# A change to a kernel

A Trainium2 kernel in raw Bass. Each change is traced through the code before it is run; then its result is given, and at the end why.

## The inputs

From the reference program:

~~~python
D_MODEL = 1024
BATCH = 1
SEQ = 256
DEPTH = 2
N_EVEN = (DEPTH + 1) // 2
N_ODD = DEPTH // 2
D_A = D_MODEL // 2
D_B = D_MODEL // 2
CONV_A = 31
CONV_B = 3
D_IN_EVEN = 2 * D_A + 3 * D_B
D_RNN = D_MODEL
RNN_BLOCK = 256
RNN_HEADS = D_RNN // RNN_BLOCK
CONV_C = 4
LRU_C = 8.0
N_EXPERTS = 16
N_EXPERT_GROUPS = 4
EXPERTS_PER_GROUP = N_EXPERTS // N_EXPERT_GROUPS
TOP_K = 2
D_EXPERT = D_MODEL
MOE_BLOCK = 128
LN_EPS = 1e-5
ALPHA = (2.0 * DEPTH) ** 0.25
BETA = (8.0 * DEPTH) ** -0.25
HEAD_DIM = 64
A_HEADS = 4
IDX_HEADS = 8
IDX_DIM = 64
DSA_TOPK_MAX = 256
DSA_IDX_SCALE = (IDX_HEADS ** -0.5) * (IDX_DIM ** -0.5)
B_HEADS = 4
MOBA_BLOCK = 256
MOBA_TOPK = 3
MOBA_Q_CHUNK = 64
C_HEADS = 8
Q_BLOCK = 128
D_FF = 2816
ROPE_THETA = 10000.0
RMS_EPS = 1e-6
A_WIDTH = A_HEADS * HEAD_DIM
B_WIDTH = B_HEADS * HEAD_DIM
C_WIDTH = C_HEADS * HEAD_DIM
MIX_WIDTH = A_WIDTH + B_WIDTH + C_WIDTH
IN_WIDTH = sum(IN_SIZES)
_drawn_inputs = setup_inputs
def setup_inputs(seed=0):
    out = dict(first_inputs(seed))
    for name, value in second_inputs(seed + 1).items():
        if name != "x":
            out[name + "_2"] = value
    return out
def setup_inputs(seed=0):
    import zlib
    import numpy as np
    out = dict(_drawn_inputs(seed))
    spreads = {}
    factors = {'even_a_ln_g': 2.682,
     'even_a_ln_b': 2.754,
     'odd_b_gate_a': 7.209,
     'odd_b_gate_x': 6.414,
     'a_q_norm_2': 6.952,
     'a_k_norm_2': 7.623,
     'b_q_norm_2': 7.714,
     'b_k_norm_2': 7.604,
     'c_q_norm_2': 6.119,
     'c_k_norm_2': 6.311}
    for name, (base, spread) in spreads.items():
        noise = np.random.default_rng([zlib.crc32(name.encode()), seed]).standard_normal(out[name].shape)
        drawn = base * np.exp(spread * noise) if base else spread * noise
        out[name] = __import__('jax').numpy.asarray(drawn.astype(out[name].dtype))
    for name, factor in factors.items():
        out[name] = (out[name] * factor).astype(out[name].dtype)
    return out
~~~

## The kernel

This version passes the check below. Parts that the changes do not touch are left out, as marked.

~~~python
from contextlib import ExitStack
import concourse.bass as bass
from concourse import mybir
ALU = mybir.AluOpType
ACT = mybir.ActivationFunctionType
AX = mybir.AxisListType.X
F32 = mybir.dt.float32
F32R = mybir.dt.float32r
I32 = mybir.dt.int32
P = 128
SEQ = 256
TB = SEQ // P
D = 1024
KC = D // P
SLOT = 2048
RAW_SLOTS = 6
SPLIT_SLOTS = 3
AHEAD = 3
DEPTH = 2
ALPHA = (2.0 * DEPTH) ** 0.25
LN_EPS = 1e-5
RMS_EPS = 1e-6
# ... lines 23 to 33 left out
CAP = 64
# ... lines 35 to 37 left out
MOE_OWN = 6
# ... lines 39 to 44 left out
D_FF = 2816
FF_COLS = 256
FF_GROUPS = D_FF // FF_COLS
FF_CHUNKS = 3 * FF_GROUPS
X_LAYERS = 5
HD = 64
IN_WIDTH = 3792
IN_COLS = 474
IN_GROUPS = IN_WIDTH // IN_COLS
AQ, AK, AV, IQ, IK, IW, BQ, BK, BV, CQ, CK, CV, CF, CG = (
    0, 256, 320, 384, 896, 960, 968, 1224, 1480, 1736, 2248, 2760, 3272, 3280)
NORM_REGIONS = ((AQ, 5), (BQ, 8), (CQ, 16))
NORM_FIRST = (0, 5, 13)
# ... lines 58 to 71 left out
C_ODD_OUT = C_GATES + 2
C_LAYERS = C_ODD_OUT + KC
C_FFN1 = 0
C_MIX_IN = C_FFN1 + FF_CHUNKS
C_MIX_OUT = C_MIX_IN + 2 * IN_GROUPS
C_FFN2 = C_MIX_OUT + KC
LAYER_CHUNKS = C_FFN2 + FF_CHUNKS
# ... lines 79 to 88 left out
        VEC_AT[_name] = _at
        _at += _rows
# ... lines 91 to 97 stand in the diff
        return self + (-n)
    def times(self, m):
        return N(self.base * m, *[(r, k * m) for r, k in self.terms])
# ... lines 101 to 116 left out
def build_program(nc, A, out):
    ctx = ExitStack()
    with ctx:
        base = (nc.sbuf_base + 63) // 64 * 64
        place = [base]
        def at(name, shape, dt=F32):
            cols = 1
            for s in shape[1:]:
                cols *= s
            t = nc.alloc_sbuf_tensor_at(name, shape, dt, offset=place[0])
            place[0] += (cols * 4 + 31) // 32 * 32
            assert place[0] <= nc.sbuf_usable_end, name
            return t
        def sem(name):
            return ctx.enter_context(nc.semaphore(name))
        raw = [at(f"raw{i}", [P, SLOT]) for i in range(RAW_SLOTS)]
        split_base = place[0]
        w_hi = [at(f"w_hi{i}", [P, SLOT], F32R) for i in range(SPLIT_SLOTS)]
        w_lo = [at(f"w_lo{i}", [P, SLOT], F32R) for i in range(SPLIT_SLOTS)]
        x = at("x", [P, TB, D])
        xt_base = place[0]
        xT_hi = at("xT_hi", [P, KC, SEQ], F32R)
        xT_lo = at("xT_lo", [P, KC, SEQ], F32R)
        ident = at("ident", [P, P])
# ... lines 141 to 147 left out
        vecs = at("vecs", [P, VEC_COLS])
# ... lines 149 to 154 left out
        rmeps = at("rmeps", [P, 1])
        onec = at("onec", [P, 1])
# ... lines 157 to 162 stand in the diff
        spt = at("spt", [P, 4, 8])
        head_gain = at("head_gain", [P, 6, HD])
        fb = at("fb", [P, C_HEADS])
        count_i = at("count_i", [P, 1], I32)
# ... lines 167 to 217 left out
        own = [at(f"moe_own{i}", [P, SLOT]) for i in range(MOE_OWN)]
# ... lines 219 to 224 left out
        xn = at("xn", [P, TB, D])
        sg = at("sg", [P, 2, 512])
        hb = at("hb", [P, 512])
        hT_hi = at("hT_hi", [P, 2, 2, SEQ], F32R)
        hT_lo = at("hT_lo", [P, 2, 2, SEQ], F32R)
        place[0] = region
        proj = at("proj", [P, TB, IN_WIDTH])
# ... lines 232 to 253 left out
        QKT_BYTES = 20 * SEQ * 4
        sq = nc.alloc_sbuf_tensor_at("sq", [P, TB, 16 * HD], F32, offset=after_qkt - QKT_BYTES)
        rt_d = nc.alloc_sbuf_tensor_at("rt_d", [P, TB, 9 * HD], F32, offset=after_qkt - QKT_BYTES + 8192)
        rt_p = nc.alloc_sbuf_tensor_at("rt_p", [P, TB, 9 * HD], F32, offset=after_qkt - QKT_BYTES + 12800)
        acc = ctx.enter_context(nc.psum_tensor("acc", [P, 4, 512], F32))
        W = ctx.enter_context(nc.psum_tensor("W", [P, 4, 512], F32))
        landed = [sem(f"landed{i}") for i in range(RAW_SLOTS)]
        hi_ready = sem("hi_ready")
        lo_ready = sem("lo_ready")
        used = sem("used")
# ... lines 264 to 270 left out
        xt_ps, xt_hi_s, xt_lo_s = sem("xt_ps"), sem("xt_hi_s"), sem("xt_lo_s")
        tm_act, tm_dve = sem("tm_act"), sem("tm_dve")
# ... lines 273 to 275 left out
        x_ready = sem("x_ready")
        ev = {n: sem("ev_" + n) for n in ("pad", "sig", "a", "bx", "tp", "tr", "product", "summed", "conv", "back", "mv", "std", "an", "an_ps", "silu", "done")}
        od = {n: sem("od_" + n) for n in ("pad", "tp", "tr", "xc", "hi", "lo", "gates", "ri", "nla", "exp", "m2", "sqrt", "h", "out_hi", "done", "sp", "sp2")}
        rt = {n: sem("rt_" + n) for n in ("logitsT", "logits_sb", "logits", "max", "exp", "chosen", "ranks", "counts", "ready")}
# ... lines 280 to 286 stand in the diff
        ov = [{n: sem(f"ov{i}_" + n) for n in ("landed", "free", "tensor", "scalar", "vector")} for i in range(DEPTH)]
        stored = sem("stored")
        block = ctx.enter_context(nc.Block())
        def slot_of(c):
            return c.base % RAW_SLOTS
        def split_slot(c):
            return c.base % SPLIT_SLOTS
# ... lines 294 to 305 left out
        def ov_done(o, step, k):
# ... lines 307 to 315 stand in the diff
            w = heads * HD
            src = proj[:, :, src_at:src_at + w].rearrange("p b (h d) -> p b h d", d=HD)
# ... lines 318 to 328 left out
        def _(sp):
# ... lines 330 to 340 left out
            def projection(c0, w, groups, n, first=0, after_moe=None):
                for j in range(first, groups):
                    for half in range(2):
                        i = 2 * j + half
                        load(c0 + i, rows(w, 512 * half, 4, n * j, n), (4, n),
                             None if after_moe is None or i >= RAW_SLOTS else (after_moe, i))
            def out_projection(c0, w, order=range(KC)):
                for i, k in enumerate(order):
                    load(c0 + i, rows(w, k * P, 1, 0, D), (1, D))
# ... lines 350 to 370 left out
            def more_rounds(layer, crowd):
                o = ov[layer]
                with crowd:
                    with sp.Fori(0, ROUNDS - 1) as r:
                        with sp.Fori(0, NE) as e:
                            for i, name in enumerate(("moe_w1", "moe_w3", "moe_w2")):
                                w = A[name][layer, bass.ds(e, 1)].rearrange("a k n -> (a k) n")
                                for kc in range(KC):
                                    sp.wait_ge(o["free"], N(KC * i + kc + 1, (r, 24 * NE), (e, 24)).v)
                                    pair = w[256 * (kc // 2):256 * (kc // 2 + 1), :].rearrange("(p k) n -> p k n", k=2)
                                    sp.dma_start(ov_raw, pair[:, kc % 2, :]).then_inc(o["landed"], 16)
            def ffn(c0, l, which):
                wg = A[f"ffn{which}_w_gate_2"][bass.ds(l, 1)].rearrange("a k n -> (a k) n")
                wu = A[f"ffn{which}_w_up_2"][bass.ds(l, 1)].rearrange("a k n -> (a k) n")
                wd = A[f"ffn{which}_w_down_2"][bass.ds(l, 1)].rearrange("a k n -> (a k) n")
                def up(w, c, j):
# ... lines 387 to 393 stand in the diff
                    load(c, src, (2, D))
# ... lines 395 to 398 left out
                for j in range(2):
# ... lines 400 to 405 left out
                    up(wu, c + 1, j + 1)
# ... lines 407 to 414 stand in the diff
                    for t in range(2):
# ... lines 416 to 427 left out
            for i, name in enumerate(("odd_w_gate_a", "odd_w_gate_x")):
                src = A[name].rearrange("a h (c p) j -> p (a h c) j", p=P)
# ... lines 430 to 436 stand in the diff
                w_out = A["w_out_2"][bass.ds(l, 1)].rearrange("a k n -> (a k) n")
# ... lines 438 to 446 stand in the diff
            def load_ln(i):
                which, layer = 1 + i % 2, i // 2
                pool.dma_start(lng[:], A[f"ln{which}_g"][layer].partition_broadcast(P)).then_inc(ln_in, 16)
# ... lines 450 to 496 left out
            layer_norm(0)
# ... lines 498 to 504 stand in the diff
                    pool.dma_start(head_gain[:, i, :], src).then_inc(mx["in"], 16)
                src = A["forget_bias_2"][bass.ds(l, 1)].rearrange("a d -> (a d)").partition_broadcast(P)
                pool.dma_start(fb[:], src).then_inc(mx["in"], 16)
# ... lines 508 to 512 left out
        def _(act):
            s = nc.scalar
            def split(c, cols=SLOT, after_moe=None):
                if after_moe is not None:
                    act.wait_ge(moe_used, MOE_LAYER * (after_moe + 1))
                act.wait_ge(landed[slot_of(c)], landed_count(c).v)
# ... lines 519 to 533 stand in the diff
                    split(c0 + (2 * j + AHEAD), n_after(c0 + (2 * j + AHEAD)))
                    act.wait_ge(used, (c0 + (2 * j + 2)).v)
                    s.activation(dst[:, 0, n * j:n * (j + 1)], W[:, (2 * j) % 4, 0:n], ACT.Copy).then_inc(tm_act, 1)
                    split(c0 + (2 * j + 1 + AHEAD), n_after(c0 + (2 * j + 1 + AHEAD)))
# ... lines 538 to 544 left out
            def layer_norm(i, c_next=None):
# ... lines 546 to 548 left out
                s.activation(std[:], mv[:, :, 1], ACT.Sqrt, bias=lneps[:]).then_inc(ln_std, 1)
# ... lines 550 to 557 stand in the diff
            projection(N(C_EVEN_IN), u_even, EVEN_IN // 512, 512)
# ... lines 559 to 599 left out
            def out_projection(c0):
                for k in range(KC):
                    split(c0 + (k + AHEAD), n_after(c0 + (k + AHEAD)) if k + AHEAD < KC else SLOT)
# ... lines 603 to 641 left out
            def more_rounds(layer):
                o = ov[layer]
                with act.Fori(0, ROUNDS - 1) as r:
                    with act.Fori(0, NE) as e:
                        k = N(0, (r, NE), (e, 1))
                        act.wait_ge(*ov_done(o, "gathered", k))
                        s.activation(xe[0][:, :, 0:CAP], W[:, 3, :].rearrange("p (k t) -> p k t", t=CAP), ACT.Copy).then_inc(o["scalar"], 1)
                        act.wait_ge(*ov_done(o, "turned", k))
                        s.activation(pickT[:], W[:, 2, 0:SEQ], ACT.Copy)
                        s.activation(gslot[:], W[:, 2, SEQ:SEQ + 1], ACT.Copy)
                        act.drain().then_inc(o["scalar"], 1)
                        act.wait_ge(o["free"], (k.times(24) + (KC + 1)).v)
                        s.activation(gated[:], W[:, 0, :], ACT.Silu).then_inc(o["scalar"], 1)
                        act.wait_ge(o["free"], (k.times(24) + (3 * KC + 1)).v)
                        s.activation(Y[:], W[:, 2, :], ACT.Copy, scale=gslot[:]).then_inc(o["scalar"], 1)
# ... lines 657 to 698 left out
            tail(N(C_ODD_OUT), 2)
# ... lines 700 to 716 stand in the diff
                    s.activation(sg[:, parity, :], W[:, 2 * parity, :], ACT.Silu).then_inc(ff["sg"], 1)
                split(c0 + 3)
# ... lines 719 to 727 left out
                for t in range(2):
                    for k in range(3):
                        i = 2 + 3 * (FF_GROUPS - 3 + t) + k
                        if i + AHEAD < FF_CHUNKS or not last:
# ... lines 732 to 747 stand in the diff
                        heads = slice(NORM_FIRST[r], NORM_FIRST[r] + n)
                        if j == NORM_GROUP[r] + 1:
                            act.wait_ge(mx["ss"], (lay.times(3) + (r + 1)).v)
# ... lines 751 to 776 left out
                for u in range(8):
# ... lines 778 to 780 left out
                    for h in range(4):
                        s.activation(Sb[:, u % 2, h, 0:n], Sb[:, u % 2, h, 0:n], ACT.Exp, bias=amax[:, u, h:h + 1],
                                     accum_out=asum[:, u, h:h + 1])
                    act.drain().then_inc(mx["p"], 1)
                    act.wait_ge(mx["t"], (lay.times(8) + (u + 1)).v)
# ... lines 786 to 806 stand in the diff
            v = nc.vector
            def rest(c, cols=SLOT):
                dve.wait_ge(hi_ready, (c + 1).v)
                v.tensor_tensor(w_lo[split_slot(c)][:, 0:cols], raw[slot_of(c)][:, 0:cols],
                                w_hi[split_slot(c)][:, 0:cols].bitcast(F32), ALU.subtract).then_inc(lo_ready, 1)
            def n_after(c):
                for a in (C_EVEN_OUT, C_ODD_OUT):
# ... lines 814 to 831 stand in the diff
                    rest(c0 + (2 * j + AHEAD), n_after(c0 + (2 * j + AHEAD)))
                    dve.wait_ge(used, (c0 + (2 * j + 2)).v)
                    v.tensor_copy(dst[:, 1, n * j:n * (j + 1)], W[:, (2 * j + 1) % 4, 0:n]).then_inc(tm_dve, 1)
                    rest(c0 + (2 * j + 1 + AHEAD), n_after(c0 + (2 * j + 1 + AHEAD)))
# ... lines 836 to 838 left out
            def layer_norm(i, ready, count):
# ... lines 840 to 865 left out
                v.drain()
# ... lines 867 to 872 stand in the diff
            v.memset(rmeps[:], RMS_EPS)
            v.memset(onec[:], 1.0)
# ... lines 875 to 1112 left out
            remainder(1, "out_hi", "done")
            tail(N(C_ODD_OUT), 2)
# ... lines 1115 to 1137 stand in the diff
                    dve.wait_ge(ff["sg"], n.v)
                    v.tensor_tensor(hb[:], W[:, 2 * parity + 1, :], sg[:, parity, :], ALU.mult)
                    v.drain().then_inc(ff["h"], 1)
                    hi, lo = (t[:, parity].rearrange("p a t -> p (a t)") for t in (hT_hi, hT_lo))
# ... lines 1142 to 1155 left out
                for t in range(2):
                    for k in range(3):
                        i = 2 + 3 * (FF_GROUPS - 3 + t) + k
                        if i + AHEAD < FF_CHUNKS or not last:
# ... lines 1160 to 1166 stand in the diff
                def head_sums(r):
                    n = NORM_REGIONS[r][1]
# ... lines 1169 to 1190 left out
                for j in range(IN_GROUPS):
# ... lines 1192 to 1195 left out
                            v.tensor_scalar(head_gain[:, i, :], head_gain[:, i, :], QK_SCALE, None, ALU.mult)
                    for r in range(3):
# ... lines 1198 to 1204 stand in the diff
                        dve.wait_ge(tm_act, N(9 + j, (l, IN_GROUPS)).v)
# ... lines 1206 to 1273 left out
                for u in range(8):
# ... lines 1275 to 1289 left out
                    if u < 6:
                        best_keys(u // 3, *((0, 3), (3, 6), (6, 8))[u % 3])
                        if u % 3 == 2:
# ... lines 1293 to 1317 stand in the diff
            def transposes(call, src, waits, first=None):
                def turn(q, b):
                    for kk in range(2):
                        k = 2 * q + kk
                        last = t.transpose(W[:, q, kk * SEQ + b * P:kk * SEQ + (b + 1) * P], src[:, b, k * P:(k + 1) * P], ident[:])
                    return last
                if first is not None:
                    pe.wait_ge(*first)
                    for q in range(4):
                        turn(q, 0)
                for sm, n in waits:
                    pe.wait_ge(sm, n)
                for q in range(4):
                    if first is None:
                        turn(q, 0)
# ... lines 1333 to 1345 stand in the diff
                        if half == 0 and j >= 2:
                            pe.wait_ge(tm_act, (before + (j - 1)).v)
                            pe.wait_ge(tm_dve, (before + (j - 1)).v)
                        hi, lo = w_hi[split_slot(c)], w_lo[split_slot(c)]
                        for k in range(4):
# ... lines 1351 to 1353 left out
                            for b in range(TB):
                                tok = slice(b * P, (b + 1) * P)
# ... lines 1356 to 1382 stand in the diff
            pe.wait_ge(consts, 1)
# ... lines 1384 to 1566 left out
            for h in range(RNN_HEADS):
                if h % 2 == 0:
                    pe.wait_ge(od["lo"], h // 2 + 1)
                for jc in range(2):
# ... lines 1571 to 1573 left out
                    for part, c in enumerate((ga, gx)):
                        for ic in range(2):
                            cols = slice((2 * h + ic) * 256 + jc * P, (2 * h + ic) * 256 + (jc + 1) * P)
                            last = exact(W[:, i % 4, part * SEQ:(part + 1) * SEQ], w_hi[split_slot(c)][:, cols], w_lo[split_slot(c)][:, cols],
                                         xT_hi[:, 2 * h + ic, :], xT_lo[:, 2 * h + ic, :], ic == 0, ic == 1)
                    last.then_inc(od["gates"], 1)
# ... lines 1580 to 1605 stand in the diff
                    up(c, 2 * (1 - j_par))
                    up(c + 1, 2 * (1 - j_par) + 1)
                    down(c + 2, j_par, n, first, False)
                group(c0 + 2, 0, h0 + 1, True)
                group(c0 + 5, 1, h0 + 2, False)
# ... lines 1611 to 1620 stand in the diff
                        pe.wait_ge(mx["qkd"], (lay + 1).times(2).v)
# ... lines 1622 to 1663 left out
                for u in range(8):
# ... lines 1665 to 1685 left out
                                            start=(kb == 0), stop=(kb == b))
# ... lines 1687 to 1703 stand in the diff
    import numpy as np
# ... lines 1705 to 1709 left out
    for name, a in {**inputs, "rope_cos": cos, "rope_sin": sin}.items():
        a = np.ascontiguousarray(a)
        arrays[f"in_{name}"] = a
        A[name] = nc.dram_tensor(f"in_{name}", a.shape, mybir.dt.from_np(a.dtype), kind="ExternalInput").ap()
# ... lines 1714 to 1717 left out
~~~

## The check

Each version is built for the chip and then run in the instruction-level simulator with its race detector on. The run must end, and the outputs must be finite and agree with the reference within bounds. A version can fail by a data race, a semaphore race, a deadlock, NaN or inf, wrong values, a read of memory that it has not written, or a refusal by the build. The simulator fills memory that was never written with NaN and refuses most reads of bytes that still belong to an earlier tile.

## Change 1, to the kernel above

~~~diff
--- before.py
+++ after.py
@@ -91,7 +91,8 @@
 VEC_COLS = _at
 class N:
     def __init__(self, base, *terms):
-        self.base, self.terms = base, terms
+        self.base = base + sum(r * k for r, k in terms if isinstance(r, int))
+        self.terms = tuple((r, k) for r, k in terms if not isinstance(r, int))
     def __add__(self, n):
         return N(self.base + n, *self.terms)
     def __sub__(self, n):
@@ -157,6 +158,7 @@
         stats = at("stats", [P, TB, 2, 6])
         mv = at("mv", [P, TB, 2])
         std = at("std", [P, TB])
+        squares = at("squares", [P, 4])
         rstd = at("rstd", [P, TB])
         nmr = at("nmr", [P, TB])
         sp8 = at("sp8", [P, 8])
@@ -280,7 +282,7 @@
         me = {n: sem("me_" + n) for n in ("pick", "ga", "xe", "pt", "pte", "sg", "h", "tr", "hT", "y", "sc")}
         moe_landed = [sem(f"moe_landed{i}") for i in range(MOE_SLOTS)]
         moe_used = sem("moe_used")
-        rm = {n: sem("rm_" + n) for n in ("ssa", "ssd", "std", "rs", "xa", "xd")}
+        rm = {n: sem("rm_" + n) for n in ("ssd", "std", "rs", "xa", "xd", "acc0", "x0", "x1a")}
         ff = {n: sem("ff_" + n) for n in ("sg", "h", "hT")}
         mx = {n: sem("mx_" + n) for n in ("in", "sq", "ss", "std", "ng", "qkp", "qkd", "dup", "qkt", "qkta", "qktd", "is", "relu",
                                           "bias", "z", "e", "ln", "nlf", "s", "sb", "p", "t", "te", "o", "at", "x", "cg", "ib")}
@@ -307,9 +309,19 @@
             engine = next(n for n, steps in OV_STEPS.items() if step in steps)
             steps = OV_STEPS[engine]
             return o[engine], (k.times(len(steps)) + (steps.index(step) + 1)).v
-        def crowded(eng, layer, later=0):
+        def crowded(eng, layer):
             eng.wait_ge(rt["ready"], layer + 1)
-            return eng.If(eng.value_load(count_i[0:1, 0:1], min_val=0, max_val=SEQ) > later * SEQ + CAP)
+            return eng.If(eng.value_load(count_i[0:1, 0:1], min_val=0, max_val=SEQ) > CAP)
+        def turned_already(call):
+            if call.base < 4:
+                return 4 * call.base
+            l, i = divmod(call.base - 4, 4)
+            return 16 + 28 * l + (0, 8, 16, 20)[i]
+        def root_count(call):
+            l, i = divmod(call.base, 3)
+            return 5 * l + (1, 3, 4)[i]
+        def turned_block(b, kc):
+            return (W, acc)[b][:, kc // 2, P * (kc % 2):P * (kc % 2 + 1)]
         def vec(name, i):
             return vecs[:, VEC_AT[name] + i:VEC_AT[name] + i + 1]
         def rotate(eng, src_at, dst_at, heads, scratch):
@@ -387,7 +399,7 @@
                     src = w[:, bass.ds(j * FF_COLS, FF_COLS)].rearrange("(k p) n -> p k n", p=P)
                     load(c, src, (KC, FF_COLS))
                 def first_after_moe(i):
-                    if which == 1:
+                    if which == 1 and l == 0:
                         sp.wait_ge(moe_used, raw_freed(1, i))
                 def down(c, j):
                     src = wd[bass.ds(j * FF_COLS, FF_COLS), :].rearrange("(k p) n -> p k n", p=P)
@@ -407,8 +419,8 @@
                     if j == 0:
                         first_after_moe(4)
                     down(c + 2, j)
-                    if j == 0 and which == 1:
-                        more_rounds(1, crowded(sp, 1, l))
+                    if j == 0 and which == 1 and l == 0:
+                        more_rounds(1, crowded(sp, 1))
                     if j == 0:
                         first_after_moe(5)
                 with sp.Fori(1, (FF_GROUPS - 1) // 2) as i:
@@ -430,7 +442,7 @@
                 load(N(C_GATES + i), src, (8, 256))
             out_projection(N(C_ODD_OUT), A["odd_w_out"][0])
             moe(1, C_ODD_OUT + KC, (od["done"], 2))
-            with sp.Fori(0, DEPTH) as l:
+            for l in range(DEPTH):
                 c0 = N(C_LAYERS).plus(l, LAYER_CHUNKS)
                 ffn(c0 + C_FFN1, l, 1)
                 w_in = A["w_in_2"][bass.ds(l, 1)].rearrange("a k n -> (a k) n")
@@ -438,9 +450,12 @@
                 projection(c0 + C_MIX_IN, w_in, IN_GROUPS, IN_COLS)
                 out_projection(c0 + C_MIX_OUT, w_out)
                 ffn(c0 + C_FFN2, l, 2)
+            rows_out = out.rearrange("a (b p) d -> p (a b) d", p=P)
+            sp.wait_ge(rm["x0"], 1 + 3 * DEPTH)
+            sp.dma_start(rows_out[:, 0, :], x[:, 0, :]).then_inc(stored, 16)
             sp.wait_ge(x_ready, X_LAYERS + 3 * DEPTH)
-            sp.dma_start(out.rearrange("a (b p) d -> p (a b) d", p=P), x[:]).then_inc(stored, 16)
-            sp.wait_ge(stored, 16)
+            sp.dma_start(rows_out[:, 1, :], x[:, 1, :]).then_inc(stored, 16)
+            sp.wait_ge(stored, 32)
         @block.gpsimd
         def _(pool):
             g = nc.gpsimd
@@ -498,7 +513,7 @@
             layer_norm(1)
             layer_norm(2)
             layer_norm(3)
-            with pool.Fori(0, DEPTH) as l:
+            for l in range(DEPTH):
                 pool.wait_ge(x_ready, (N(X_LAYERS - 1, (l, 3))).v)
                 for i, name in enumerate(("a_q_norm_2", "a_k_norm_2", "b_q_norm_2", "b_k_norm_2", "c_q_norm_2", "c_k_norm_2")):
                     src = A[name][bass.ds(l, 1)].rearrange("a d -> (a d)").partition_broadcast(P)
@@ -519,15 +534,15 @@
                 if c.terms or c.base >= SPLIT_SLOTS:
                     act.wait_ge(used, (c - (SPLIT_SLOTS - 1)).v)
                 s.activation(w_hi[split_slot(c)][:, 0:cols], raw[slot_of(c)][:, 0:cols], ACT.Copy).then_inc(hi_ready, 1)
-            def transposed(call, gain=None):
+            def transposed(call):
                 for q in range(4):
-                    act.wait_ge(xt_ps, (call.times(4) + (q + 1)).v)
-                    if gain is None:
-                        last = s.activation(xT_hi[:, 2 * q:2 * q + 2, :].rearrange("p a t -> p (a t)"), W[:, q, :], ACT.Copy)
-                    else:
-                        for kk in range(2):
-                            last = s.activation(xT_hi[:, 2 * q + kk, :], W[:, q, kk * SEQ:(kk + 1) * SEQ], ACT.Copy,
-                                                scale=gain(2 * q + kk))
+                    act.wait_ge(xt_ps, turned_already(call) + q + 1)
+                    s.activation(xT_hi[:, 2 * q:2 * q + 2, :].rearrange("p a t -> p (a t)"), W[:, q, :], ACT.Copy).then_inc(xt_hi_s, 1)
+            def turned(call, gain, b, pairs=range(4)):
+                for q in pairs:
+                    act.wait_ge(xt_ps, turned_already(call) + 4 * b + q + 1)
+                    for kc in (2 * q, 2 * q + 1):
+                        last = s.activation(xT_hi[:, kc, b * P:(b + 1) * P], turned_block(b, kc), ACT.Copy, scale=gain(kc))
                     last.then_inc(xt_hi_s, 1)
             def projection(c0, dst, groups, n):
                 for j in range(groups):
@@ -550,8 +565,8 @@
                 act.wait_ge(ln_rs, i + 1)
                 s.activation(x[:, 1, :], x[:, 1, :], ACT.Identity, bias=nmr[:, 1:2], scale=rstd[:, 1:2]).then_inc(ln_x1a, 1)
                 if c_next is not None:
-                    split(N(c_next + 1), after_moe=i // 2)
-                    split(N(c_next + 2), after_moe=i // 2)
+                    for k in range(1, AHEAD - 1 if c_next == C_LAYERS else AHEAD):
+                        split(N(c_next + k), after_moe=i // 2)
             transposed(N(0))
             for c in range(AHEAD):
                 split(N(c))
@@ -700,17 +715,34 @@
             layer_norm(2)
             experts(1)
             layer_norm(3, C_LAYERS)
-            def rms(call):
+            def rms(call, at0, gain):
+                own = slice(0, 512)
+                s.activation(std[:, 0:1], onec[:], ACT.Sqrt)
+                act.wait_ge(rm["x0"], (call + 1).v)
+                s.activation(xn[:, 0, own], x[:, 0, own], ACT.Square, scale=D ** -0.5, accum_out=squares[:, 0:1])
+                act.drain()
+                act.wait_ge(rm["ssd"], at0.times(2).v + 1)
+                s.activation(std[:, 0:1], squares[:, 0:1], ACT.Sqrt, bias=squares[:, 1:2]).then_inc(rm["std"], 1)
+                act.wait_ge(rm["rs"], root_count(call))
+                s.activation(xn[:, 0, :], x[:, 0, :], ACT.Copy, scale=rstd[:, 0:1]).then_inc(rm["xa"], 1)
+                act.wait_ge(rm["x1a"], (call + 1).v)
+                s.activation(xn[:, 1, own], x[:, 1, own], ACT.Square, scale=D ** -0.5, accum_out=squares[:, 2:3])
+                act.drain()
+                xt = N(call.base + call.base // 3 + 4)
+                turned(xt, gain, 0, range(2))
+                act.wait_ge(rm["ssd"], at0.times(2).v + 2)
+                s.activation(std[:, 1:2], squares[:, 2:3], ACT.Sqrt, bias=squares[:, 3:4]).then_inc(rm["std"], 1)
+                turned(xt, gain, 0, range(2, 4))
+                turned(xt, gain, 1)
+            def mean_squares(call):
                 act.wait_ge(x_ready, (call + X_LAYERS).v)
-                s.activation(xn[:, 0, :], x[:, 0, :], ACT.Square, accum_out=std[:, 0:1])
-                act.drain().then_inc(rm["ssa"], 1)
-                act.wait_ge(rm["ssd"], (call + 1).v)
-                s.activation(std[:], std[:], ACT.Sqrt, bias=rmeps[:], scale=1.0 / D).then_inc(rm["std"], 1)
-                act.wait_ge(rm["rs"], (call + 1).v)
-                s.activation(xn[:, 0, :], x[:, 0, :], ACT.Copy, scale=rstd[:, 0:1]).then_inc(rm["xa"], 1)
+                for b in range(TB):
+                    s.activation(sq[:, b, :], x[:, b, :], ACT.Square, scale=D ** -0.5, accum_out=squares[:, b:b + 1])
+                act.drain()
+                s.activation(std[:], squares[:, 0:TB], ACT.Sqrt, bias=rmeps[:]).then_inc(rm["std"], 1)
             def gain_of(name, l):
                 a = VEC_AT[name]
-                return lambda k: vecs[:, bass.ds(l * KC + (a + k), 1)]
+                return lambda k: vecs[:, l * KC + a + k:l * KC + a + k + 1]
             def ffn(c0, last):
                 def silu(parity, consumed):
                     act.wait_ge(used, consumed.v)
@@ -732,16 +764,16 @@
                             split(c0 + (i + AHEAD))
                         if k == 0:
                             silu(1 - t, c0 + (i + 1))
-                if not last:
-                    split(c0 + (FF_CHUNKS - 1 + AHEAD))
             def mixer(l, c0):
                 lay = N(0, (l, 1))
                 c = c0 + C_MIX_IN
                 for j in range(IN_GROUPS):
                     split(c + (2 * j + 3), 4 * IN_COLS if 2 * j + 3 < 16 else D)
                     act.wait_ge(used, (c + (2 * j + 2)).v)
+                    if j == 0:
+                        act.wait_ge(rm["rs"], root_count(N(1, (l, 3))))
                     s.activation(proj[:, 0, IN_COLS * j:IN_COLS * (j + 1)], W[:, (2 * j) % 4, 0:IN_COLS],
-                                 ACT.Copy).then_inc(tm_act, 1)
+                                 ACT.Copy, scale=rstd[:, 0:1]).then_inc(tm_act, 1)
                     split(c + (2 * j + 4), 4 * IN_COLS if 2 * j + 4 < 16 else D)
                     for r in range(3):
                         at0, n = NORM_REGIONS[r]
@@ -786,21 +818,23 @@
                     s.activation(PT[:, :, 0:n], acc[:, 0:b + 1, :].rearrange("p a (h k) -> p (a h) k", k=n),
                                  ACT.Copy).then_inc(mx["te"], 1)
                 transposed(N(6, (l, 4)))
-                for k in range(KC):
+                for k in range(KC - 1):
                     split(c0 + (C_MIX_OUT + k + AHEAD), D if k + AHEAD < KC else SLOT)
-            with act.Fori(0, DEPTH) as l:
+            for l in range(DEPTH):
                 c0 = N(C_LAYERS).plus(l, LAYER_CHUNKS)
-                rms(N(0, (l, 3)))
-                transposed(N(4, (l, 4)), gain_of("ffn1_norm_2", l))
+                rms(N(0, (l, 3)), N(0, (l, 2)), gain_of("ffn1_norm_2", l))
+                split(c0 + (AHEAD - 1))
                 ffn(c0 + C_FFN1, False)
-                rms(N(1, (l, 3)))
-                transposed(N(5, (l, 4)), gain_of("mix_norm_2", l))
+                for b in range(TB):
+                    turned(N(5, (l, 4)), gain_of("mix_norm_2", l), b)
+                split(c0 + (C_FFN1 + FF_CHUNKS - 1 + AHEAD))
+                mean_squares(N(1, (l, 3)))
                 mixer(l, c0)
-                rms(N(2, (l, 3)))
-                transposed(N(7, (l, 4)), gain_of("ffn2_norm_2", l))
+                rms(N(2, (l, 3)), N(1, (l, 2)), gain_of("ffn2_norm_2", l))
+                split(c0 + (C_MIX_OUT + KC - 1 + AHEAD))
                 ffn(c0 + C_FFN2, True)
-                with act.If(l < DEPTH - 1):
-                    for k in range(AHEAD):
+                if l < DEPTH - 1:
+                    for k in range(AHEAD - 1):
                         split(c0 + (LAYER_CHUNKS + k))
         @block.vector
         def _(dve):
@@ -814,18 +848,19 @@
                     if a <= c.base < a + KC:
                         return D
                 return SLOT
-            def transposed(call, gain=None):
+            def transposed(call):
                 for q in range(4):
-                    dve.wait_ge(xt_hi_s, (call.times(4) + (q + 1)).v)
+                    dve.wait_ge(xt_hi_s, turned_already(call) + q + 1)
                     hi = xT_hi[:, 2 * q:2 * q + 2, :].rearrange("p a t -> p (a t)").bitcast(F32)
                     lo = xT_lo[:, 2 * q:2 * q + 2, :].rearrange("p a t -> p (a t)")
-                    if gain is None:
-                        last = v.tensor_tensor(lo, W[:, q, :], hi, ALU.subtract)
-                    else:
-                        for kk in range(2):
-                            cols = slice(kk * SEQ, (kk + 1) * SEQ)
-                            last = v.scalar_tensor_tensor(lo[:, cols], W[:, q, cols], gain(2 * q + kk), hi[:, cols],
-                                                          ALU.mult, ALU.subtract)
+                    v.tensor_tensor(lo, W[:, q, :], hi, ALU.subtract).then_inc(xt_lo_s, 1)
+            def turned(call, gain, b, pairs=range(4)):
+                for q in pairs:
+                    dve.wait_ge(xt_hi_s, turned_already(call) + 4 * b + q + 1)
+                    for kc in (2 * q, 2 * q + 1):
+                        tok = slice(b * P, (b + 1) * P)
+                        last = v.scalar_tensor_tensor(xT_lo[:, kc, tok], turned_block(b, kc), gain(kc), xT_hi[:, kc, tok].bitcast(F32),
+                                                      ALU.mult, ALU.subtract)
                     last.then_inc(xt_lo_s, 1)
             def projection(c0, dst, groups, n):
                 for j in range(groups):
@@ -867,6 +902,9 @@
                 v.tensor_tensor(x[:, 1, 512:], x[:, 1, 512:], lnb[:, 512:], ALU.add)
                 v.drain()
                 dve.wait_ge(ln_x1, i + 1)
+                if i == 3:
+                    dve.sem_inc(rm["x0"], 1)
+                    dve.sem_inc(rm["x1a"], 1)
                 dve.sem_inc(x_ready, 1)
             v.memset(zeros[:].bitcast(F32), 0.0)
             v.memset(lneps[:], LN_EPS)
@@ -1115,23 +1153,41 @@
             layer_norm(2, used, C_ODD_OUT + KC)
             experts(1)
             layer_norm(3, me["sc"], 2 * NE)
-            def rms(call):
-                dve.wait_ge(x_ready, (call + X_LAYERS).v)
-                v.tensor_tensor_reduce(xn[:, 1, :], x[:, 1, :], x[:, 1, :], 1.0, 0.0, ALU.mult, ALU.add, std[:, 1:2])
+            def add_first(call, scale):
+                dve.wait_ge(rm["acc0"], call.v)
+                v.scalar_tensor_tensor(x[:, 0, :], acc[:, 0:2, :].rearrange("p a n -> p (a n)"), scale, x[:, 0, :], ALU.mult, ALU.add)
+                v.drain().then_inc(rm["x0"], 1)
+            def add_second(count, scale):
+                dve.wait_ge(used, count.v)
+                v.scalar_tensor_tensor(x[:, 1, 0:512], acc[:, 2, :], scale, x[:, 1, 0:512], ALU.mult, ALU.add)
+                v.drain().then_inc(rm["x1a"], 1)
+                v.scalar_tensor_tensor(x[:, 1, 512:], acc[:, 3, :], scale, x[:, 1, 512:], ALU.mult, ALU.add)
+                v.drain().then_inc(x_ready, 1)
+            def square_half(b):
+                v.tensor_tensor_reduce(xn[:, b, 512:], x[:, b, 512:], x[:, b, 512:], 1.0 / D, RMS_EPS, ALU.mult, ALU.add,
+                                       squares[:, 2 * b + 1:2 * b + 2])
                 v.drain().then_inc(rm["ssd"], 1)
-                dve.wait_ge(rm["std"], (call + 1).v)
-                v.reciprocal(rstd[:], std[:])
+            def reciprocal_root(count, blocks):
+                dve.wait_ge(rm["std"], count)
+                v.reciprocal(rstd[:, blocks], std[:, blocks])
                 v.drain().then_inc(rm["rs"], 1)
+            def rms(call, gain, second=None):
+                if second is None:
+                    dve.wait_ge(x_ready, (call + X_LAYERS).v)
+                square_half(0)
+                reciprocal_root(root_count(call), slice(0, 1))
+                if second is not None:
+                    second()
+                square_half(1)
+                xt = N(call.base + call.base // 3 + 4)
+                turned(xt, gain, 0, range(1))
+                reciprocal_root(root_count(call) + 1, slice(1, 2))
                 v.tensor_scalar(xn[:, 1, :], x[:, 1, :], rstd[:, 1:2], None, ALU.mult).then_inc(rm["xd"], 1)
-            def add_to_x(count, scale):
-                dve.wait_ge(used, count.v)
-                for b in range(TB):
-                    v.scalar_tensor_tensor(x[:, b, :], acc[:, 2 * b:2 * b + 2, :].rearrange("p a n -> p (a n)"), scale,
-                                           x[:, b, :], ALU.mult, ALU.add)
-                v.drain().then_inc(x_ready, 1)
+                turned(xt, gain, 0, range(1, 4))
+                turned(xt, gain, 1)
             def gain_of(name, l):
                 a = VEC_AT[name]
-                return lambda k: vecs[:, bass.ds(l * KC + (a + k), 1)]
+                return lambda k: vecs[:, l * KC + a + k:l * KC + a + k + 1]
             def ffn(c0, sg0, last):
                 def hidden(parity, consumed, n):
                     dve.wait_ge(used, consumed.v)
@@ -1160,7 +1216,6 @@
                             rest(c0 + (i + AHEAD))
                         if k == 1:
                             hidden(1 - t, c0 + (i + 1), sg0 + (FF_GROUPS - 1 + t))
-                add_to_x(c0 + FF_CHUNKS, 0.5)
             def mixer(l, c0):
                 lay = N(0, (l, 1))
                 c = c0 + C_MIX_IN
@@ -1198,7 +1253,8 @@
                         if j == NORM_GROUP[r] + 1:
                             head_sums(r)
                     dve.wait_ge(used, (c + (2 * j + 2)).v)
-                    v.tensor_copy(proj[:, 1, IN_COLS * j:IN_COLS * (j + 1)], W[:, (2 * j + 1) % 4, 0:IN_COLS]).then_inc(tm_dve, 1)
+                    v.tensor_scalar(proj[:, 1, IN_COLS * j:IN_COLS * (j + 1)], W[:, (2 * j + 1) % 4, 0:IN_COLS], rstd[:, 1:2], None,
+                                    ALU.mult).then_inc(tm_dve, 1)
                     rest(c + (2 * j + 4), 4 * IN_COLS if 2 * j + 4 < 16 else D)
                     if j == INDEX_GROUP + 1:
                         v.drain()
@@ -1293,25 +1349,35 @@
                             chosen_bias(u // 3)
                 finish(7)
                 transposed(N(6, (l, 4)))
-                for k in range(KC - 1):
+                for k in range(KC - 2):
                     rest(c0 + (C_MIX_OUT + k + AHEAD), D if k + AHEAD < KC else SLOT)
-                add_to_x(c0 + (C_MIX_OUT + KC), 1.0)
-            with dve.Fori(0, DEPTH) as l:
+            for l in range(DEPTH):
                 c0 = N(C_LAYERS).plus(l, LAYER_CHUNKS)
-                rms(N(0, (l, 3)))
-                rest(c0)
+                if l == 0:
+                    rms(N(0), gain_of("ffn1_norm_2", l))
+                    rest(c0)
                 rest(c0 + 1)
-                transposed(N(4, (l, 4)), gain_of("ffn1_norm_2", l))
                 rest(c0 + 2)
                 ffn(c0 + C_FFN1, N(0, (l, 2 * FF_GROUPS)), False)
-                rms(N(1, (l, 3)))
+                add_first(N(1, (l, 3)), 0.5)
+                turned(N(5, (l, 4)), gain_of("mix_norm_2", l), 0)
+                add_second(c0 + (C_FFN1 + FF_CHUNKS), 0.5)
+                turned(N(5, (l, 4)), gain_of("mix_norm_2", l), 1)
                 rest(c0 + (C_FFN1 + FF_CHUNKS - 1 + AHEAD))
-                transposed(N(5, (l, 4)), gain_of("mix_norm_2", l))
+                reciprocal_root(root_count(N(1, (l, 3))), slice(0, TB))
                 mixer(l, c0)
-                rms(N(2, (l, 3)))
+                add_first(N(2, (l, 3)), 1.0)
+                rms(N(2, (l, 3)), gain_of("ffn2_norm_2", l), lambda: add_second(c0 + (C_MIX_OUT + KC), 1.0))
+                rest(c0 + (C_MIX_OUT + KC - 2 + AHEAD))
                 rest(c0 + (C_MIX_OUT + KC - 1 + AHEAD))
-                transposed(N(7, (l, 4)), gain_of("ffn2_norm_2", l))
                 ffn(c0 + C_FFN2, N(FF_GROUPS, (l, 2 * FF_GROUPS)), True)
+                if l < DEPTH - 1:
+                    rest(c0 + LAYER_CHUNKS)
+                add_first(N(3, (l, 3)), 0.5)
+                if l < DEPTH - 1:
+                    rms(N(3, (l, 3)), gain_of("ffn1_norm_2", l + 1), lambda: add_second(c0 + LAYER_CHUNKS, 0.5))
+                else:
+                    add_second(c0 + LAYER_CHUNKS, 0.5)
         @block.tensor
         def _(pe):
             t = nc.tensor
@@ -1333,13 +1399,39 @@
                     turn(q, 1).then_inc(xt_ps, 1)
             def wait_xT(call, kc=KC - 1):
                 if kc % 2 == 0 or kc == KC - 1:
-                    pe.wait_ge(xt_lo_s, (call.times(4) + max(kc // 2 + 1, 2)).v)
+                    pe.wait_ge(xt_lo_s, turned_already(call) + max(kc // 2 + 1, 2))
+            def turn_block(call, b, src, ready):
+                pe.wait_ge(*ready)
+                for q in range(4):
+                    for kc in (2 * q, 2 * q + 1):
+                        last = t.transpose(turned_block(b, kc), src[:, b, kc * P:(kc + 1) * P], ident[:])
+                    last.then_inc(xt_ps, 1)
+            def wait_block(call, b, kc):
+                if kc % 2 == 0:
+                    pe.wait_ge(xt_lo_s, turned_already(call) + 4 * b + kc // 2 + 1)
             def exact(out, a_hi, a_lo, b_hi, b_lo, first, last):
                 t.matmul(out, a_hi, b_hi, start=first, stop=False)
                 t.matmul(out, a_hi, b_lo, start=False, stop=False)
                 return t.matmul(out, a_lo, b_hi, start=False, stop=last)
-            def projection(c0, groups, n, before, call):
-                for j in range(groups):
+            def projection(c0, groups, n, before, call, second=None):
+                if second is not None:
+                    def block(half, b):
+                        c = c0 + half
+                        pe.wait_ge(lo_ready, (c + 1).v)
+                        hi, lo = w_hi[split_slot(c)], w_lo[split_slot(c)]
+                        for k in range(4):
+                            kc = 4 * half + k
+                            wait_block(call, b, kc)
+                            tok = slice(b * P, (b + 1) * P)
+                            last = exact(W[:, b, 0:n], xT_hi[:, kc, tok], xT_lo[:, kc, tok],
+                                         hi[:, k * n:(k + 1) * n], lo[:, k * n:(k + 1) * n], kc == 0, kc == KC - 1)
+                        return last
+                    block(0, 0)
+                    second()
+                    block(1, 0)
+                    block(0, 1).then_inc(used, 1)
+                    block(1, 1).then_inc(used, 1)
+                for j in range(0 if second is None else 1, groups):
                     for half in range(2):
                         c = c0 + (2 * j + half)
                         pe.wait_ge(lo_ready, (c + 1).v)
@@ -1356,27 +1448,32 @@
                                 last = exact(W[:, (2 * j + b) % 4, 0:n], xT_hi[:, kc, tok], xT_lo[:, kc, tok],
                                              hi[:, k * n:(k + 1) * n], lo[:, k * n:(k + 1) * n], kc == 0, kc == KC - 1)
                         last.then_inc(used, 1)
-            def into_acc(c, kn, a_hi, a_lo, first, final):
+            def into_acc(c, kn, a_hi, a_lo, first, final, ends=False, midway=None):
                 pe.wait_ge(lo_ready, (c + 1).v)
                 hi, lo = w_hi[split_slot(c)], w_lo[split_slot(c)]
-                for k in range(kn):
-                    for b in range(TB):
-                        tok = slice(b * P, (b + 1) * P)
-                        st, sp_ = first and k == 0, final and k == kn - 1
-                        for n in range(2):
-                            cols = slice(k * D + 512 * n, k * D + 512 * (n + 1))
-                            t.matmul(acc[:, 2 * b + n, :], a_hi(k)[:, tok], hi[:, cols], start=st, stop=False)
-                            t.matmul(acc[:, 2 * b + n, :], a_hi(k)[:, tok], lo[:, cols], start=False, stop=False)
-                        for n in range(2):
-                            cols = slice(k * D + 512 * n, k * D + 512 * (n + 1))
-                            last = t.matmul(acc[:, 2 * b + n, :], a_lo(k)[:, tok], hi[:, cols], start=False, stop=sp_)
+                steps = [(k, b) for b in range(TB) for k in range(kn)] if final else [(k, b) for k in range(kn) for b in range(TB)]
+                for k, b in steps:
+                    tok = slice(b * P, (b + 1) * P)
+                    st, sp_ = first and k == 0, final and k == kn - 1
+                    for n in range(2):
+                        cols = slice(k * D + 512 * n, k * D + 512 * (n + 1))
+                        t.matmul(acc[:, 2 * b + n, :], a_hi(k)[:, tok], hi[:, cols], start=st, stop=False)
+                        t.matmul(acc[:, 2 * b + n, :], a_hi(k)[:, tok], lo[:, cols], start=False, stop=False)
+                    for n in range(2):
+                        cols = slice(k * D + 512 * n, k * D + 512 * (n + 1))
+                        last = t.matmul(acc[:, 2 * b + n, :], a_lo(k)[:, tok], hi[:, cols], start=False, stop=sp_)
+                    if ends and (k, b) == (kn - 1, 0):
+                        last.then_inc(rm["acc0"], 1)
+                    if midway is not None and (k, b) == (0, 1):
+                        midway()
                 last.then_inc(used, 1)
-            def out_projection(c0, halves=()):
+            def out_projection(c0, halves=(), ends=False):
                 for kc in range(KC):
                     if kc % 4 == 0:
                         for sm in halves:
                             pe.wait_ge(sm, kc // 4 + 1)
-                    into_acc(c0 + kc, 1, lambda k: xT_hi[:, kc, :], lambda k: xT_lo[:, kc, :], kc == 0, kc == KC - 1)
+                    into_acc(c0 + kc, 1, lambda k: xT_hi[:, kc, :], lambda k: xT_lo[:, kc, :], kc == 0, kc == KC - 1,
+                             ends and kc == KC - 1)
             pe.wait_ge(ident_ok, 1)
             transposes(N(0), x, ((x_ready, 1),))
             projection(N(C_EVEN_IN), EVEN_IN // 512, 512, N(0), N(0))
@@ -1580,26 +1677,39 @@
             pe.drain().then_inc(used, 2)
             out_projection(N(C_ODD_OUT), [od["done"]])
             experts(1)
-            def ffn(c0, h0, call):
-                def up(c, bank, first=False):
+            def ffn(c0, h0, call, norm_count, midway=None):
+                def up(c, bank):
                     pe.wait_ge(lo_ready, (c + 1).v)
                     hi, lo = w_hi[split_slot(c)], w_lo[split_slot(c)]
                     for f in range(2):
                         for kc in range(KC):
-                            if first and f == 0:
-                                wait_xT(call, kc)
                             cols = slice(kc * FF_COLS + f * P, kc * FF_COLS + (f + 1) * P)
                             last = exact_w(W[:, bank, f * SEQ:(f + 1) * SEQ], hi[:, cols], lo[:, cols], kc)
                     last.then_inc(used, 1)
-                def exact_w(out, hi, lo, kc):
-                    t.matmul(out, hi, xT_hi[:, kc, :], start=(kc == 0), stop=False)
-                    t.matmul(out, hi, xT_lo[:, kc, :], start=False, stop=False)
-                    return t.matmul(out, lo, xT_hi[:, kc, :], start=False, stop=(kc == KC - 1))
-                def down(c, parity, n, first, final):
+                def up_block(c, bank, b):
+                    pe.wait_ge(lo_ready, (c + 1).v)
+                    hi, lo = w_hi[split_slot(c)], w_lo[split_slot(c)]
+                    for f in range(2):
+                        for kc in range(KC):
+                            if f == 0:
+                                wait_block(call, b, kc)
+                            cols = slice(kc * FF_COLS + f * P, kc * FF_COLS + (f + 1) * P)
+                            last = exact_w(W[:, bank, f * SEQ + b * P:f * SEQ + (b + 1) * P], hi[:, cols], lo[:, cols], kc,
+                                           slice(b * P, (b + 1) * P))
+                    return last
+                def exact_w(out, hi, lo, kc, tok=slice(0, SEQ)):
+                    t.matmul(out, hi, xT_hi[:, kc, tok], start=(kc == 0), stop=False)
+                    t.matmul(out, hi, xT_lo[:, kc, tok], start=False, stop=False)
+                    return t.matmul(out, lo, xT_hi[:, kc, tok], start=False, stop=(kc == KC - 1))
+                def down(c, parity, n, first, final, midway=None):
                     pe.wait_ge(ff["hT"], n.v)
-                    into_acc(c, 2, lambda k: hT_hi[:, parity, k, :], lambda k: hT_lo[:, parity, k, :], first, final)
-                up(c0, 0, True)
-                up(c0 + 1, 1)
+                    into_acc(c, 2, lambda k: hT_hi[:, parity, k, :], lambda k: hT_lo[:, parity, k, :], first, final, final, midway)
+                turn_block(call, 0, xn, (rm["xa"], norm_count))
+                up_block(c0, 0, 0)
+                turn_block(call, 1, xn, (rm["xd"], norm_count))
+                up_block(c0 + 1, 1, 0)
+                up_block(c0, 0, 1).then_inc(used, 1)
+                up_block(c0 + 1, 1, 1).then_inc(used, 1)
                 first = True
                 def group(c, j_par, n, first):
                     pe.wait_ge(ff["h"], n.v)
@@ -1611,10 +1721,11 @@
                 with pe.Fori(0, (FF_GROUPS - 3) // 2) as i:
                     for p in range(2):
                         group((c0 + (8 + 3 * p)).plus(i, 6), p, (h0 + (3 + p)).plus(i, 2), False)
-                down(c0 + (FF_CHUNKS - 1), 0, h0 + FF_GROUPS, False, True)
+                down(c0 + (FF_CHUNKS - 1), 0, h0 + FF_GROUPS, False, True, midway)
             def mixer(l, c0):
                 lay = N(0, (l, 1))
-                projection(c0 + C_MIX_IN, IN_GROUPS, IN_COLS, N(9, (l, IN_GROUPS)), N(5, (l, 4)))
+                projection(c0 + C_MIX_IN, IN_GROUPS, IN_COLS, N(9, (l, IN_GROUPS)), N(5, (l, 4)),
+                           lambda: turn_block(N(5, (l, 4)), 1, x, (x_ready, N(X_LAYERS + 1, (l, 3)).v)))
                 pe.wait_ge(mx["dup"], (lay + 1).v)
                 for i in range(10):
                     if i == 6:
@@ -1687,17 +1798,13 @@
                     last.then_inc(mx["o"], 1)
                 transposes(N(6, (l, 4)), attn, ((mx["at"], (lay + 1).times(8).v), (mx["cg"], (lay + 1).v)))
                 wait_xT(N(6, (l, 4)))
-                out_projection(c0 + C_MIX_OUT)
-            with pe.Fori(0, DEPTH) as l:
+                out_projection(c0 + C_MIX_OUT, ends=True)
+            for l in range(DEPTH):
                 c0 = N(C_LAYERS).plus(l, LAYER_CHUNKS)
-                def norm(call):
-                    transposes(N(4 + call, (l, 4)), xn, ((rm["xd"], N(min(call, 2) + 1, (l, 3)).v),), (rm["xa"], N(min(call, 2) + 1, (l, 3)).v))
-                norm(0)
-                ffn(c0 + C_FFN1, N(0, (l, 2 * FF_GROUPS)), N(4, (l, 4)))
-                norm(1)
+                ffn(c0 + C_FFN1, N(0, (l, 2 * FF_GROUPS)), N(4, (l, 4)), 2 * l + 1,
+                    lambda: turn_block(N(5, (l, 4)), 0, x, (rm["x0"], N(2, (l, 3)).v)))
                 mixer(l, c0)
-                norm(3)
-                ffn(c0 + C_FFN2, N(FF_GROUPS, (l, 2 * FF_GROUPS)), N(7, (l, 4)))
+                ffn(c0 + C_FFN2, N(FF_GROUPS, (l, 2 * FF_GROUPS)), N(7, (l, 4)), 2 * l + 2)
 SMALL_LOADS = 4 + sum(len(names) for names in VEC_SETS)
 _OUT = (1, SEQ, D)
 def kernel(**inputs):
~~~

### Trace

1. The hunks in order.
   - `N` folds integer terms into `base`. A new `squares` [P,4] takes 32 bytes a partition in the layout of `at`. The `rm` semaphores become ssd, std, rs, xa, xd, acc0, x0, x1a.
   - `crowded` loses `later`. `turned_already`, `root_count` and `turned_block` are added; block 0 goes to W, block 1 to acc.
   - SP: Fori becomes a Python loop, and the output is stored per block after `rm["x0"]` and `x_ready`.
   - ACT: `transposed` loses its gain; `turned`, a two-part `rms` and `mean_squares` are added; projections are scaled by `rstd`; splits are moved.
   - DVE: the matching `turned`, `add_first`, `add_second`, `square_half`, `reciprocal_root` and `rms`, with rests moved.
   - PE: `turn_block`, `wait_block`, a blockwise first projection group, a final `into_acc` in block order with acc0 and midway, and `up_block`.

2. `N` folding. `N(2, (l, 3))` with l=1 gives base 5 and no terms. Fori registers are not ints, so their terms stay. `c0` at l=1 is C_LAYERS+LAYER_CHUNKS, and `split_slot` and `slot_of` take the true base modulo 3 and 6, so they name the real chunk's slot.

3. Counts for acc0 and x0. acc0 rises at each `ends` call, in ffn1, out projection and ffn2: three per layer. `add_first` waits 1, 2, 3, then 4, 5, 6. x0 is 1 after `layer_norm(3)` and reaches 7, which SP waits for as `1 + 3 * DEPTH`. x_ready is 5 after the norms and reaches 11, which SP also waits for. Both agree.

4. Counts for std and rs. ACT increments std twice in `rms`, once in `mean_squares` and twice in `rms`: 5 per layer. `root_count` gives 5l+(1,3,4). DVE waits 1,2 / 3 / 4,5, then 6,7 / 8 / 9,10. ssd has two per rms; `at0.times(2)+1` gives 1,2 for at0=0 and 3,4 for at0=1, up to 7,8. No gap.

5. Is the new dummy Sqrt into `std[:, 0:1]` ordered with DVE's earlier reads? Before call 0, ACT waited `ln_rs`. Before call 2, it waited `rs` at root_count(1), which follows the reciprocal that read std. `squares` column 0 is written by ACT and then drained before the same engine uses it; column 1 is covered by the ssd wait. The order holds.

6. Final `into_acc` with kn=2: the steps are (0,0),(1,0),(0,1),(1,1). acc0 rises at (1,0), then `midway` fires after (0,1). DVE then reads acc banks 0 and 1 while PE writes banks 2 and 3. `turn_block(N(5),0,x)` waits x0 ≥ 2+3l and writes W. Block 1 is turned into acc only after x_ready ≥ 6+3l, which follows `add_second`'s reads of banks 2 and 3. No bank is shared.

7. First mixer group. `block(0,0)` writes W bank 0, columns 0:474, after `wait_block` for q=0, so ACT and DVE have read bank 0. `block(1,0)` continues kc 4..7. `block(0,1)` writes bank 1 after q=3. The used increments come to two, then j=1 takes banks 2 and 3. Counts for the tm waits are unchanged. `up_block` similarly starts columns of bank 0 only after q=0, and its start clears bits of finished groups only, which loses no data under the PSUM rules of the Trainium skill.

8. Transposition counts. Increments of xt_ps: calls 0..3 give 16. Per layer, call 4 gives 8, call 5 gives 8, call 6 (`transposes` of attn) gives 4 and call 7 gives 8, total 28. `turned_already` gives for l=0: 16, 24, 32, 36 for calls 4, 5, 6, 7. These offsets match the increments. The next layer's call 8 gives 44 = 36+8.

9. Which call number does `rms` hand to `turned`? ACT and DVE both use `xt = N(call.base + call.base // 3 + 4)`.
   - call 0: 0+0+4 = 4, and PE's ffn1 uses `N(4, (l, 4))` = 4. Equal.
   - call 3 (l=1, ffn1): 3+1+4 = 8. PE uses 8. Equal.
   - call 2 (l=0, ffn2): 2+0+4 = 6. PE uses `N(7, (l, 4))` = 7. Not equal.
   - call 5 (l=1, ffn2): 5+1+4 = 10, PE uses 11. Not equal.

10. Could 6 be meant, with another count making up for it? The mixer's own `transposed(N(6, (l, 4)))` on ACT waits xt_ps ≥ 33, 34, 35, 36. Those four increments are made by `transposes(N(6...), attn, ...)`, before ffn2. In `rms(N(2))`, ACT's `turned(xt, gain, 0, range(2))` waits `turned_already(6) + 0 + 1` = 33 and 34, while xt_ps is already 36. Both waits pass at once. The increments for xn's block 0 are 37 to 40.

11. What then orders ACT's read with PE's write? ACT issues the scaled copy of xn block 0 with `.then_inc(rm["xa"], 1)`, waits `rm["x1a"]`, squares half of block 1, drains, then reads `turned_block(0, kc)` = W bank 0, columns 0:128 and 128:256. PE waits only `(rm["xa"], norm_count)` and transposes xn into those bytes. x1a comes from DVE's `add_second`, which waits for out projection, before `turn_block`. Nothing ACT waits for lies after PE's writes to W bank 0. PE writes and ACT reads one bank with no edge between them.

12. DVE repeats this: `turned(xt, gain, 0, range(1))` waits xt_hi_s ≥ 33, already 36 after call 6, and reads W bank 0 and xT_hi, which ACT is writing. For b=1, the waits are 37..40, which block 0's increments meet, so reads of acc can precede block 1's transposes. The Trainium skill's PSUM page says any two of these engines on one bank and quadrant at once collide and that nothing stalls them.

13. Does a hang precede it? The total increments are unchanged, PE's `wait_block(call 7, ...)` asks 37..44, and ACT and DVE still post them too early. Chunk order on ACT and DVE remains c0, c0+1, c0+2 into each ffn, with c0+LAYER_CHUNKS handled at the layer end. Nothing stops the run before layer 0's ffn2. W holds the old attn transposes, so stale data is finite rather than unwritten.

14. Forecast. The certain fault is the call number 6 in place of 7 in the second rms of each layer: ACT and DVE reads of W and acc are unordered with PE's transposes on every schedule. The race detector should report this first; wrong values would follow only if it were missed.

Verdict before the run: it fails with a data race (chance of passing: 3 in 100).

### Result

The version deadlocked.

~~~text
DeadlockException: Deadlock detected!
simulate(): machine quiescent with 25 timeline(s) still parked — deadlock:
  core 0 I-10516: parked on SemWait { wait: SyncWait { sync_type: semaphore, id: 107, ant_name: Some("lo_ready"), wait_mode: sem_ge_imm, wait_value: Some(37), wait_reg: None }, receive_overhead_ns: 12 }
  core 0 I-1458: parked on SemWait { wait: SyncWait { sync_type: semaphore, id: 107, ant_name: Some("lo_ready"), wait_mode: sem_ge_imm, wait_value: Some(37), wait_reg: None }, receive_overhead_ns: 0 }
  core 0 I-1950: parked on SemWait { wait: SyncWait { sync_type: semaphore, id: 119, ant_name: Some("tm_act"), wait_mode: sem_ge_imm, wait_value: Some(12), wait_reg: None }, receive_overhead_ns: 8 }
  core 0 I-2835: parked on SemWait { wait: SyncWait { sync_type: semaphore, id: 116, ant_name: Some("xt_ps"), wait_mode: sem_ge_imm, wait_value: Some(21), wait_reg: None }, receive_overhead_ns: 8 }
[cut]
~~~

## Trying a fix

The cut message gives no engines; its numbers fit one cycle. Chunk C_LAYERS is likely 36, so `lo_ready` 37 is `up_block(c0, 0, 0)`, and `xt_ps` 21 is ACT's block-1 wait in call 4, 16 + 4 + 1. At layer 0, DVE runs the new `rms(N(0), ...)` before `rest(c0)`. Its last `turned` needs ACT's block-1 copies, hence `turn_block(call, 1, ...)`, which PE issues only after `up_block(c0, 0, 0)`, which needs `rest(c0)`. The remainder must precede `rms`, as `rest(c0 + LAYER_CHUNKS)` already does before the next layer, keeping PE's overlap. Behind it waits the race of steps 9 to 12: both `xt` formulas give 6 and 10 for 7 and 11. Using `(call.base + 1) // 3` gives 4, 7, 8 and 11.

~~~diff
--- before.py
+++ after.py
@@ -729,5 +729,5 @@
                 s.activation(xn[:, 1, own], x[:, 1, own], ACT.Square, scale=D ** -0.5, accum_out=squares[:, 2:3])
                 act.drain()
-                xt = N(call.base + call.base // 3 + 4)
+                xt = N(call.base + (call.base + 1) // 3 + 4)
                 turned(xt, gain, 0, range(2))
                 act.wait_ge(rm["ssd"], at0.times(2).v + 2)
@@ -1180,5 +1180,5 @@
                     second()
                 square_half(1)
-                xt = N(call.base + call.base // 3 + 4)
+                xt = N(call.base + (call.base + 1) // 3 + 4)
                 turned(xt, gain, 0, range(1))
                 reciprocal_root(root_count(call) + 1, slice(1, 2))
@@ -1355,6 +1355,6 @@
                 c0 = N(C_LAYERS).plus(l, LAYER_CHUNKS)
                 if l == 0:
+                    rest(c0)
                     rms(N(0), gain_of("ffn1_norm_2", l))
-                    rest(c0)
                 rest(c0 + 1)
                 rest(c0 + 2)
~~~

PE's first `up_block` no longer depends on the end of DVE's `rms`, and its second chunk follows both block transposes. The early remainder needs only ACT's split of that chunk, likely made inside `layer_norm(3, C_LAYERS)`. The corrected call numbers make the second rms wait for 37 to 44, matching PE. Remaining risks are buffer aliases or counts in left-out lines that the deadlock hid; the printed counts agree, so passing is more likely than not. Chance of passing: 77 in 100.

The patched version passed the check.

The run confirms that the cycle is gone; the patched version was not run on a chip, and the move of `rest(c0)` and the corrected call numbers were not tested apart. The patch cures it with the blockwise overlap kept, though DVE's `square_half(0)` now waits behind `rest(c0)`. "The remainder must precede `rms`" is too strong: preceding the block-1 waits suffices. "37 to 44" holds in layer 0; layer 1 gives 65 to 72. Chunk 36 and ACT's split rest on left-out lines.

## Why change 1 failed

The deciding rule is the code's: each engine's waits stand in stream order, so work that another engine needs must not stand behind a wait on that engine's later work. The Trainium skill's debugging page names unsatisfiable waits as a cause of hangs, and its PSUM page gives VectorE and ScalarE strict FIFO queues. A chip would hang too (not run).

Before the change, PE transposed both blocks ahead of its first weight wait, and DVE issued `rest(c0)` before `transposed`.

The trace in hindsight. Step 13 went wrong in "Nothing stops the run before layer 0's ffn2". Its premise, "Chunk order on ACT and DVE remains c0, c0+1, c0+2 into each ffn", is true, but order among chunks was taken for order against the block transposes. Step 14's "The race detector should report this first" fell with it, since the run stops in layer 0's ffn1, before the mismatched call is reached. Step 7 also approved `up_block` on its bank alone and did not test its `pe.wait_ge(lo_ready, (c + 1).v)`. Listing DVE's `rms(N(0), ...)` then `rest(c0)` beside PE's `up_block(c0, 0, 0)` then `turn_block(call, 1, ...)` shows the cycle.

The other entries are safe. At the mixer's entry DVE's loop at the end of ffn1, with `last` False, has reached i = 31 and so chunk FF_CHUNKS + 1, which makes C_MIX_IN and C_MIX_IN + 1 ready before DVE waits for block 1. At the mixer's end DVE's loop reaches k = KC-3, so chunk C_MIX_OUT + KC is ready before ffn2. Layer 1's c0 gets `rest(c0 + LAYER_CHUNKS)` before its `rms`.

The mismatch in steps 9 to 12 (6 for 7, 10 for 11) is real by the code, but its outcome was not run: a wait for a count that the same engine has already waited for, as ACT's for 33 and 34, orders nothing new. The patched version does not have it.

To carry over. When a matmul on the first block is moved ahead of the second block's transposes, check on every entry, the first layer included, that its weight chunk is released before the releasing engine waits for the second block.
